# A change to a kernel

A Trainium2 kernel in Tile. Each change is traced through the code before it is run; then its result is given, and at the end why.

## The inputs

From the reference program:

~~~python
D_MODEL = 1024
BATCH = 1
SEQ = 512
DEPTH = 2
MEM_LEN = 256
GRID_W = 64
CHUNK = 128
Q_BLOCK = 128
EPS = 1e-6
GM_GROUPS = 4
GM_GROUP_DIM = 128
GM_WIDTH = GM_GROUPS * GM_GROUP_DIM
HEAD_DIM = 64
N_Q_HEADS = 8
N_KV_HEADS = 2
Q_PER_KV = N_Q_HEADS // N_KV_HEADS
ATT_WIDTH = N_Q_HEADS * HEAD_DIM
KV_WIDTH = N_KV_HEADS * HEAD_DIM
ROPE_THETA = 10000.0
MIX_WIDTH = GM_WIDTH + ATT_WIDTH
IN_WIDTH = 2 * GM_WIDTH + ATT_WIDTH + 2 * KV_WIDTH
SPLITS = (GM_WIDTH, 2 * GM_WIDTH, 2 * GM_WIDTH + ATT_WIDTH, 2 * GM_WIDTH + ATT_WIDTH + KV_WIDTH)
X_HEADS = 4
X_HEAD_DIM = D_MODEL // X_HEADS
N_EXPERTS = 16
EC_FACTOR = 2
EXPERT_FF = 1024
kernel_name = 'hybrid_gmlp_gqa_ec_encoder'
_drawn_inputs = setup_inputs
def setup_inputs(seed: int = 0) -> dict:
    key = jax.random.key(seed)
    ks = jax.random.split(key, 24)
    def nrm(k, shape, scale):
        return jax.random.normal(k, shape, jnp.float32) * scale
    def gain(k, shape):
        return 1.0 + 0.05 * jax.random.normal(k, shape, jnp.float32)
    L, D = DEPTH, D_MODEL
    return {
        'x': nrm(ks[0], (BATCH, SEQ, D), 1.0),
        'mem': nrm(ks[1], (BATCH, MEM_LEN, D), 1.0),
        'mix_norm_g': gain(ks[2], (L, D)),
        'w_in': nrm(ks[3], (L, D, IN_WIDTH), D ** -0.5),
        'gm_v_norm_g': gain(ks[4], (L, GM_WIDTH)),
        'gm_w_s': nrm(ks[5], (L, GM_GROUPS, CHUNK, CHUNK), CHUNK ** -0.5),
        'gm_b_s': gain(ks[6], (L, GM_GROUPS, CHUNK)),
        'q_norm_g': gain(ks[7], (L, HEAD_DIM)),
        'k_norm_g': gain(ks[8], (L, HEAD_DIM)),
        'branch_norm_g': gain(ks[9], (L, 2, GM_WIDTH)),
        'w_out': nrm(ks[10], (L, MIX_WIDTH, D), MIX_WIDTH ** -0.5),
        'xattn_norm_g': gain(ks[11], (L, D)),
        'mem_norm_g': gain(ks[12], (D,)),
        'xattn_w_q': nrm(ks[13], (L, D, D), D ** -0.5),
        'xattn_w_kv': nrm(ks[14], (L, D, 2 * D), D ** -0.5),
        'xattn_w_o': nrm(ks[15], (L, D, D), D ** -0.5),
        'ffn_norm_g': gain(ks[16], (L, D)),
        'w_router': nrm(ks[17], (L, D, N_EXPERTS), D ** -0.5),
        'w_gate': nrm(ks[18], (L, N_EXPERTS, D, EXPERT_FF), D ** -0.5),
        'w_up': nrm(ks[19], (L, N_EXPERTS, D, EXPERT_FF), D ** -0.5),
        'w_down': nrm(ks[20], (L, N_EXPERTS, EXPERT_FF, D), EXPERT_FF ** -0.5),
        'final_norm_g': gain(ks[21], (D,)),
    }
def setup_inputs(seed=0):
    import zlib
    import numpy as np
    out = dict(_drawn_inputs(seed))
    spreads = {}
    factors = {'xattn_norm_g': 5.971, 'mem_norm_g': 5.861, 'ffn_norm_g': 2.703}
    for name, (base, spread) in spreads.items():
        noise = np.random.default_rng([zlib.crc32(name.encode()), seed]).standard_normal(out[name].shape)
        drawn = base * np.exp(spread * noise) if base else spread * noise
        out[name] = jnp.asarray(drawn.astype(out[name].dtype))
    for name, factor in factors.items():
        out[name] = (out[name] * factor).astype(out[name].dtype)
    return out
~~~

## The kernel

This version passes the check below. Parts that the changes do not touch are left out, as marked.

~~~python
import functools
import itertools
import math
from contextlib import ExitStack
import numpy as np
import concourse.bass as bass
import concourse.mybir as mybir
F32 = mybir.dt.float32
F32R = mybir.dt.float32r
I32 = mybir.dt.int32
BF16 = mybir.dt.bfloat16
AF = mybir.ActivationFunctionType
ALU = mybir.AluOpType
AX = mybir.AxisListType
PSUM = bass.MemoryType.PSUM
P = 128
D = 1024
S = 512
L = 2
M = 256
TT = S // P
KD = D // P
NE = 16
CAP = 64
FF = 1024
NH = 8
EPS = 1e-6
class Pieces:
    def __init__(self, t):
        self.t, self.i = t, 0
    def tile(self, shape, dt, name, tag):
        i, n = self.i, shape[1]
        self.i = (i + n) % self.t.shape[1]
        return self.t[:, i:i + n]
def build(tc, a, out):
# ... lines 36 to 38 left out
    def pool(stack, name, bufs=1, **kw):
        return stack.enter_context(tc.tile_pool(name=name, bufs=bufs, reuse_waits="tile", **kw))
    base = pool(es, "base")
    wk = pool(es, "wk", 2)
    RD, RM = 4, 15
    kvp = pool(es, "kvp", 2, side="right")
    KV_FROM = 3
    ring, spare, loads = [None], [False], [0]
    ps = ent(tc.tile_pool(name="ps", bufs=4, space=PSUM))
    def bank(tag):
        return ps.tile([P, 512], F32, name=tag, tag=tag, bufs=4 if tag == "acc" else 2)
    turn = [0]
    def bank2():
        turn[0] ^= 1
        return bank("ms"[turn[0]])
    def slot(shape, dt, nm):
        loads[0] += 1
        if spare[0] and loads[0] % 8 == 0:
            return kvp.tile(shape, dt, name=nm, tag="k")
        return ring[0].tile(shape, dt, name=nm, tag="w")
    def load(src, b, c):
        t = slot([P, b, c], F32, "w")
        nc.sync.dma_start(t, src)
        return t
    def split_ps(p, hi, lo, col=None):
        if col is None:
            first = nc.scalar.activation(hi, p, AF.Copy)
            nc.vector.tensor_tensor(lo, p, hi.bitcast(F32), op=ALU.subtract)
        else:
            first = nc.scalar.activation(hi, p, AF.Copy, scale=col)
            nc.vector.scalar_tensor_tensor(lo, p, col, hi.bitcast(F32), op0=ALU.mult, op1=ALU.subtract)
        return first
    def mm3(o, lh, ll, rh, rl, start, stop):
        nc.tensor.matmul(o, lh, rh, start=start, stop=False)
        nc.tensor.matmul(o, lh, rl, start=False, stop=False)
        nc.tensor.matmul(o, ll, rh, start=False, stop=stop)
    def sumsq(dst, src, n):
        j = wk.tile([P, 512], BF16, name="junk", bufs=1)
        return nc.scalar.activation(j[:, 0:n], src, AF.Square, accum_out=dst)
    def rstd_from(dst, ssq, n, more=None):
        sh = list(ssq.shape)
        w = max(math.prod(sh[1:]), TT)
        if len(sh) == 2:
            v, t = (wk.tile([P, w], F32, name=nm, tag=f"{nm}{w}")[:, 0:sh[1]] for nm in ("nv", "nt"))
        else:
            v, t = (wk.tile(sh, F32, name=nm, tag=f"{nm}{w}") for nm in ("nv", "nt"))
        vec = nc.vector
        if more is None:
            vec.tensor_scalar(v, ssq, n * EPS, None, op0=ALU.add)
        else:
            vec.scalar_tensor_tensor(v, ssq, n * EPS, more, op0=ALU.add, op1=ALU.add)
        y = dst.bitcast(I32)
        vec.tensor_scalar(y, v.bitcast(I32), 1, None, op0=ALU.arith_shift_right)
        vec.tensor_scalar(y, y, -1, 0x5F3759DF, op0=ALU.mult, op1=ALU.add)
        vec.tensor_tensor(t, dst, dst, op=ALU.mult)
        vec.tensor_tensor(t, t, v, op=ALU.mult)
        vec.scalar_tensor_tensor(t, t, -10 / 3, t, op0=ALU.add, op1=ALU.mult)
        vec.scalar_tensor_tensor(dst, t, 5.0, dst, op0=ALU.add, op1=ALU.mult)
        c = 3 / 8 * n ** 0.5
        vec.scalar_tensor_tensor(t, dst, -9 / 128 * c, dst, op0=ALU.mult, op1=ALU.mult)
        vec.tensor_tensor(t, t, v, op=ALU.mult)
        vec.scalar_tensor_tensor(dst, t, 1.5 * c, dst, op0=ALU.add, op1=ALU.mult)
    pe = [None]
    def warm(n, after):
        p = bank("acc")
        for _ in range(n):
            nosync(nc.tensor.matmul(p[:, 0:P], ident, ident, start=True, stop=True), after, "fills a wait")
    def x_stats():
        return (wk.tile([P, 2, TT], F32, name="ssq_x", tag="ssq_x"), wk.tile([P, TT], F32, name="r_x", tag="r_x"))
    def half_sumsq(ssq, t, half, src=None):
        return sumsq(ssq[:, half, t:t + 1], (x if src is None else src)[:, t, half * 512:(half + 1) * 512], 512)
    def tsl(t):
        return slice(t * P, (t + 1) * P)
    def nosync(after, before, why):
        tc.add_manual_dep(after.ins, before.ins.name,
                          mybir.DependencyInfo(mybir.DependencyClass.NoSync, mybir.DependencyReason.DATA), reason=why)
    WARM = (12, (2, 1, 1, 1, 1, 1, 1, 1), 4, 3)
    x = base.tile([P, TT, D], F32, name="x")
    xin = a["x"].rearrange("(t p) d -> p t d", p=P)
    nc.sync.dma_start(x[:, 0], xin[:, 0])
    ident = base.tile([P, P], F32, name="ident")
    nc.scalar.dma_start(ident, a["cst"][:, 0:P])
    cols = base.tile([P, 80], F32, name="cols")
    nc.scalar.dma_start(cols, a["cols"])
    rkc = base.tile([P, P + 1], F32, name="rkc")
    earlier, slots = rkc[:, 0:P], rkc[:, P:]
    wrt = base.tile([P, L, KD, NE], F32, name="wrt")
    ones = base.tile([P, 1], F32, name="ones")
    nc.vector.memset(ones, 1.0)
    ones_b = base.tile([P, 64], BF16, name="ones_b")
    nc.vector.memset(ones_b, 1.0)
    C_MIX, C_XAT, C_FFN, C_BR, C_MEM, C_BS = 0, 16, 32, 48, 64, 72
    def col(base_, l, k):
        return cols[:, base_ + l * 8 + k:base_ + l * 8 + k + 1]
    def x_transposed(hs, t, halves=(0, 1), tag=None):
        for half in halves:
            p = bank(tag) if tag else bank2()
            for kk in range(4):
                k = half * 4 + kk
                nc.tensor.transpose(p[:, tsl(kk)], x[:, t, tsl(k)], ident)
            p3 = p.rearrange("p (k s) -> p k s", k=4)
            last = split_ps(p3, hs[half][0][:, :, tsl(t)], hs[half][1][:, :, tsl(t)])
        return last
    def aT_tiles(aTp):
        return [(aTp.tile([P, 4, S], F32R, name="ah", tag="aT"), aTp.tile([P, 4, S], F32R, name="al", tag="aT"))
                for _ in range(2)]
    def stream(wp, src, c0, width, gain=None):
        kp = 2048 // width
        n = 512 // width
        v = src.rearrange("(k p) c -> p k c", p=P)
        nk = v.shape[1]
        for k0 in range(0, nk, kp):
            wt = load(v[:, k0:k0 + kp, c0:c0 + width], kp, width)
            yield from split_w(wp, wt, k0, gain)
    def split_sb(src, hi, lo, eng):
        nc.scalar.activation(hi, src, AF.Copy)
        eng.tensor_tensor(lo, src, hi.bitcast(F32), op=ALU.subtract)
    def split_w(wp, wt, k0, gain=None, eng=None):
        kp, width = wt.shape[1], wt.shape[2]
        n = 512 // width
        for s0 in range(0, kp, n):
            hi = wp.tile([P, n, width], F32R, name="wh", tag="wh")
            lo = wp.tile([P, n, width], F32R, name="wl", tag="wl")
# ... lines 162 to 168 left out
    def tok_group(wp, tag, aT, src, c0, width, evac, gain=None, post=None, mids=(), by=None, parts=None):
        mids = list(mids)
        banks = [bank(tag) if tag else bank2() for _ in range(TT)]
        nk = src.shape[0] // P
        def mm(part, t):
            for k, wh, wl in part:
                h, lo = aT[k // 4]
                mm3(banks[t][:, 0:width], h[:, k % 4, tsl(t)], lo[:, k % 4, tsl(t)], wh, wl, k == 0, k == nk - 1)
        held = []
        for part in parts or stream(wp, src, c0, width, gain):
            if post is not None and part[-1][0] >= nk - 2 * len(part):
                held += part
                if part[-1][0] < nk - 1:
                    continue
                part = held
                for t in range(TT + 1):
                    if t < TT:
                        mm(part, t)
                        evac(t, banks[t][:, 0:width])
                    if t > 0:
                        post(t - 1)
                return
            for one in part:
                for t in range(TT):
                    mm([one], t)
            if mids:
                for _ in range(-(-len(mids) // ((by or nk - 2) - part[-1][0]))):
                    mids.pop(0)()
        for t in range(TT):
            evac(t, banks[t][:, 0:width])
    mem_src = a["mem"].rearrange("(t p) d -> p t d", p=P)
    def kv_tiles():
        spare[0] = False
        return kvp.tile([P, KD, M], F32, name="KT", tag="k"), kvp.tile([P, 2, D], F32, name="V", tag="k")
    rm = base.tile([P, 2], F32, name="rm")
    def mem_transposed(mem, mTh, mTl, first):
        if first:
            ssm = wk.tile([P, 2, 2], F32, name="ssm")
            for t in range(2):
                for half in range(2):
                    half_sumsq(ssm, t, half, mem)
            rstd_from(rm, ssm[:, 0], D, ssm[:, 1])
        for t in range(2):
            nc.vector.tensor_scalar(mem[:, t], mem[:, t], rm[:, t:t + 1], None, op0=ALU.mult)
        for k2 in range(KD // 2):
            p = bank2()
            for i in range(2):
                for t in range(2):
                    nc.tensor.transpose(p[:, tsl(i * 2 + t)], mem[:, t, tsl(2 * k2 + i)], ident)
            for i in range(2):
                k = 2 * k2 + i
                split_ps(p[:, i * M:(i + 1) * M], mTh[:, k], mTl[:, k], col(C_MEM, 0, k))
    def kv_stream(wp, l, q):
        return stream(wp, a["xattn_w_kv"][l], q * 512, 512)
    def k_group(wp, n, mTs, KT, parts):
        ac = [bank("acc") for _ in range(4)]
        for part in parts:
            for k, wh, wl in part:
                for c in range(4):
                    mm3(ac[c][:, 0:M], wh[:, tsl(c)], wl[:, tsl(c)], mTs[0][:, k], mTs[1][:, k], k == 0, k == KD - 1)
        for c in range(4):
            nc.scalar.copy(KT[:, n * 4 + c], ac[c][:, 0:M])
    def v_group(wp, n, mTs, V, parts):
        ac = [bank("acc") for _ in range(2)]
        for part in parts:
            for k, wh, wl in part:
                for c in range(2):
                    mm3(ac[c], mTs[0][:, k, tsl(c)], mTs[1][:, k, tsl(c)], wh, wl, k == 0, k == KD - 1)
        for c in range(2):
            nc.scalar.copy(V[:, c, n * 512:(n + 1) * 512], ac[c])
    class Final:
        def __init__(self):
            (a01, self.r), (b01, _) = x_stats(), x_stats()
            self.ssq = [a01[:, 0], a01[:, 1], b01[:, 0], b01[:, 1]]
            o = [slot([P, 2, D], F32, "o") for _ in range(2)]
            self.o = [o[t // 2][:, t % 2] for t in range(TT)]
        def load_gain(self):
            self.fg = slot([P, D], F32, "fg")
            nc.sync.dma_start(self.fg, a["fg"])
        def added(self, c0, cw, t):
            i = (0, 512, 768).index(c0)
            sumsq(self.ssq[i][:, t:t + 1], x[:, t, c0:c0 + cw], cw)
            if i == 2 and t in (0, TT - 1):
                self.scale(0 if t == 0 else 1, t + 1)
        def scale(self, t0, t1):
            if t0 == 0:
                for t in range(2):
                    nc.gpsimd.tensor_tensor(self.o[t][:, 0:768], x[:, t, 0:768], self.fg[:, 0:768], op=ALU.mult)
            ts = slice(t0, t1)
            s01 = self.ssq[3][:, ts]
            nc.vector.tensor_tensor(s01, self.ssq[0][:, ts], self.ssq[1][:, ts], op=ALU.add)
            rstd_from(self.r[:, ts], s01, D, self.ssq[2][:, ts])
            for t in range(t0, t1):
# ... lines 262 to 266 left out
                nc.sync.dma_start(out.rearrange("(t p) d -> p t d", p=P)[:, t], o)
    for l in range(L):
        dense = ExitStack()
        wps = ExitStack()
        wp = pool(wps, f"wp{l}", 3)
        aTp = pool(dense, f"aT{l}", 4)
        s2 = ExitStack()
        ring[0] = pool(s2, f"ringd{l}", RD, side="right")
        atp = pool(s2, f"atp{l}", 2)
        s1 = ExitStack()
        at = pool(s1, f"at{l}")
        hT = aT_tiles(aTp)
        ssq, rx = x_stats()
        kv_w = [load(a["w_in"][l].rearrange("(k p) c -> p k c", p=P)[:, 0:4, 1536:1792], 4, 256)]
        if l == 0:
            for t in range(1, TT):
                nc.sync.dma_start(x[:, t], xin[:, t])
        kv_w.append(load(a["w_in"][l].rearrange("(k p) c -> p k c", p=P)[:, 4:8, 1536:1792], 4, 256))
        if l == 0:
            nc.scalar.dma_start(rkc, a["cst"][:, P:])
            nc.scalar.dma_start(wrt, a["wrt"])
            nc.gpsimd.tensor_tensor(wrt, wrt, cols[:, C_FFN:C_FFN + 16].rearrange("p (l k) -> p l k", l=L)[:, :, :, None]
                                    .broadcast_to([P, L, KD, NE]), op=ALU.mult)
        rows = at.tile([P, 768], F32, name="rows")
        nc.sync.dma_start(rows, a["rows"][:, l])
        wsT = at.tile([P, 4, P], F32, name="wsT")
        nc.sync.dma_start(wsT, a["wsT"][:, l * 4:(l + 1) * 4])
        rp = at.tile([P, 2, 2, TT, 64], F32, name="rp")
        for i in range(2):
            nc.sync.dma_start(rp[:, i], a["rope"])
        for i in range(2):
            for j in range(2):
                o0 = 512 + (2 * i + j) * 64
                nc.gpsimd.tensor_tensor(rp[:, i, j], rp[:, i, j],
                                        rows[:, None, o0:o0 + 64].broadcast_to([P, TT, 64]), op=ALU.mult)
        w_in = a["w_in"][l]
        gmix = (C_MIX, l)
        qd = at.tile([P, TT, 8, 64], F32, name="qd", tag="qd")
        kd = at.tile([P, TT, 2, 64], F32, name="kd")
        vv = at.tile([P, TT, P], F32, name="vv")
        sq = wk.tile([P, TT, 10], F32, name="sq")
        def qk_in(src, dst, nh, i, t, ssq):
            r = rx[:, t:t + 1]
            s3 = src.rearrange("p (h d) -> p h d", h=nh)
            raw = at.tile([P, 8, 64], F32, name="raw", tag="rj", bufs=3)[:, 0:nh]
            nc.scalar.activation(raw, s3, AF.Copy, scale=r)
            j = at.tile([P, 8, 64], F32, name="rj", tag="rj", bufs=3)[:, 0:nh]
            nc.scalar.activation(j, s3, AF.Square, scale=r)
            nc.vector.scalar_tensor_tensor(dst, s3, r, rp[:, i, 0, t][:, None, :].broadcast_to([P, nh, 64]),
                                           op0=ALU.mult, op1=ALU.mult)
            nc.vector.tensor_reduce(ssq, j, axis=AX.X, op=ALU.add)
            t1 = at.tile([P, 8, 64], F32, name="rt", tag="rj", bufs=3)[:, 0:nh]
            s4 = raw.rearrange("p h (i two) -> p h i two", two=2)
            t4 = t1.rearrange("p h (i two) -> p h i two", two=2)
            st4 = rp[:, i, 1, t].rearrange("p (i two) -> p i two", two=2)
            for o in range(2):
                nc.gpsimd.tensor_tensor(t4[:, :, :, o], s4[:, :, :, 1 - o],
                                        st4[:, None, :, o].broadcast_to([P, nh, 32]), op=ALU.mult)
            nc.vector.tensor_tensor(dst, dst, t1, op=ALU.add)
        def kv_evac(t, b):
            qk_in(b[:, 0:P], kd[:, t], 2, 1, t, sq[:, t, 8:10])
            nc.scalar.activation(vv[:, t], b[:, P:M], AF.Copy, scale=rx[:, t:t + 1])
        banks = [bank2() for _ in range(TT)]
        parts = [[], []]
        def kv_mm(half, t):
            if t == 0:
                for part in split_w(wp, kv_w[half], half * 4, gmix):
                    parts[half] += part
            for k, wh, wl in parts[half]:
                h, lo = hT[half]
                mm3(banks[t][:, 0:256], h[:, k % 4, tsl(t)], lo[:, k % 4, tsl(t)], wh, wl, k == 0, k == KD - 1)
        seq = [(half, t) for half in range(2) for t in range(TT)]
        for i in range(len(seq) + 2):
            if i < len(seq):
                last = x_transposed(hT, seq[i][1], (seq[i][0],), "acc")
            if i >= 2:
                kv_mm(*seq[i - 2])
        for half, t in seq:
            nosync(half_sumsq(ssq, t, half), last, "after the transposed tokens")
        rstd_from(rx, ssq[:, 0], D, ssq[:, 1])
        for t in range(TT):
            kv_evac(t, banks[t][:, 0:256])
        def pair_transposed(src, h):
            p = bank("m")
            for t in range(TT):
                nc.tensor.transpose(p[:, tsl(t)], src[:, t, h:h + 2].rearrange("p h d -> p (h d)"), ident)
            return p
        HALF = (slice(0, 64), slice(64, P))
        ks = []
        def k_scaled():
            rk = wk.tile([P, TT, 2], F32, name="rk")
            rstd_from(rk, sq[:, :, 8:10], 64)
            nc.vector.tensor_tensor(kd, kd, rk[:, :, :, None].broadcast_to([P, TT, 2, 64]), op=ALU.mult)
        kp = []
        def k_stack(i):
            if i == 0:
                kp.append(pair_transposed(kd, 0))
            p, own, other = kp[0], HALF[i], HALF[1 - i]
            kh = at.tile([P, S], F32R, name="kh", bufs=2)
            kl = at.tile([P, S], F32R, name="kl", bufs=2)
            split_ps(p[own], kh[own], kl[own])
            nc.scalar.activation(kh[other], p[own], AF.Copy)
            nc.vector.tensor_tensor(kl[other], p[own], kh[own].bitcast(F32), op=ALU.subtract)
            ks.append((kh, kl))
        def rest():
            pass
# ... lines 373 to 375 left out
        qsc = wk.tile([P, TT, 8], F32, name="qsc")
        rstd_from(qsc, sq[:, :, 0:8], 64)
        nqsc = wk.tile([P, TT, 8], F32, name="nqsc")
        nc.vector.tensor_scalar(nqsc, qsc, -0.125, None, op0=ALU.mult)
        nc.vector.tensor_scalar(qsc, qsc, 0.125, None, op0=ALU.mult)
        ath = atp.tile([P, 4, S], F32R, name="ath", tag="a2")
        atl = atp.tile([P, 4, S], F32R, name="atl", tag="a2")
        sqs = at.tile([P, S], F32, name="sqs")
        last_exp = [None]
        def q_stack(h):
            p = pair_transposed(qd, h)
            both = []
            for i in range(2):
                own, other = HALF[i], HALF[1 - i]
                qs = at.tile([P, S], F32R, name="qs", bufs=3)
                nc.scalar.activation(qs[own], p[own], AF.Copy)
                nc.vector.tensor_tensor(qs[other], p[own], qs[own].bitcast(F32), op=ALU.subtract)
                both.append(qs)
            return both
        def probs(h, qs, t):
# ... lines 396 to 399 left out
            m = wk.tile([P, 1], F32, name="m", bufs=4)
            nc.vector.tensor_reduce(m, s, axis=AX.X, op=ALU.max)
            nb = wk.tile([P, 1], F32, name="nb", bufs=4)
            nc.vector.tensor_tensor(nb, m, nqsc[:, t, h:h + 1], op=ALU.mult)
            pt = at.tile([P, S], F32, name="P", bufs=7)
            rs = wk.tile([P, 1], F32, name="rs", bufs=4)
            last_exp[0] = nc.scalar.activation(pt, s, AF.Exp, bias=nb, scale=qsc[:, t, h:h + 1], accum_out=rs)
            ri = wk.tile([P, 1], F32, name="ri", bufs=4)
# ... lines 408 to 410 left out
        def p_transposed(Ps, kt):
            p = bank("m")
            for t in range(TT):
                nc.tensor.transpose(p[:, tsl(t)], Ps[t][:, tsl(kt)], ident)
            o = at.tile([P, S], F32, name="PT", bufs=5)
            nc.scalar.copy(o, p)
            return o
        def pv_step(pv, hp, kt, pair):
            kvh = hp // 2
            for i in range(2):
                nc.tensor.matmul(pv[i * 64:(i + 1) * 64], vv[:, kt, kvh * 64:(kvh + 1) * 64], pair[i],
                                 start=kt == 0, stop=kt == TT - 1)
        def pv_out(pv, hp):
            if hp == 0:
                nc.scalar.activation(sqs, pv, AF.Square)
            else:
                sqt = at.tile([P, S], F32, name="sqt", tag="rj", bufs=3)
                nc.scalar.activation(sqt, pv, AF.Square)
                nc.gpsimd.tensor_tensor(sqs, sqs, sqt, op=ALU.add)
            split_ps(pv, ath[:, hp], atl[:, hp], col(C_BR, l, 4 + hp))
# ... lines 431 to 449 left out
        v = at.tile([P, TT, S], F32, name="v")
        u = at.tile([P, TT, S], F32, name="u", tag="qd")
        ssv = wk.tile([P, TT], F32, name="ssv")
        tok_group(wp, "acc", hT, w_in, 512, 512,
                  lambda t, b: nc.vector.tensor_scalar(v[:, t], b, rx[:, t:t + 1], None, op0=ALU.mult), gmix)
        def gelu(dst, src, **kw):
            g = nc.scalar.activation(dst, src, AF.Gelu_apprx_tanh, **kw)
            nosync(g, last_exp, "one table switch")
# ... lines 458 to 461 left out
        rv = wk.tile([P, TT], F32, name="rv")
# ... lines 463 to 466 left out
        r_at = wk.tile([P, TT], F32, name="r_at")
# ... lines 468 to 471 left out
        def out_proj(tag, pair, r0, n, r, **kw):
            def evac(t, b):
                xs_ = x[:, t, n * 512:(n + 1) * 512]
                nc.vector.scalar_tensor_tensor(xs_, b, r[:, t:t + 1], xs_, op0=ALU.mult, op1=ALU.add)
            tok_group(wp, tag, [pair], a["w_out"][l][r0:r0 + 512], n * 512, 512, evac, **kw)
        ssg = wk.tile([P, TT], F32, name="ssg")
        r_gm = wk.tile([P, TT], F32, name="r_gm")
        gmh = aTp.tile([P, 4, S], F32R, name="gmh", tag="aT")
        gml = aTp.tile([P, 4, S], F32R, name="gml", tag="aT")
# ... lines 481 to 498 left out
        if l == 0:
            mTs = [atp.tile([P, KD, M], F32R, name="mT", tag="a2") for _ in range(2)]
            mem_transposed(load(mem_src, 2, D), *mTs, first=True)
            KT, V = kv_tiles()
# ... lines 503 to 505 left out
        hT = [(aTp.tile([P, 4, S], F32R, name="ah", tag="aT"), aTp.tile([P, 4, S], F32R, name="al", tag="aT")),
              (xb.tile([P, 4, S], F32R, name="ah1", tag="ah1"), xb.tile([P, 4, S], F32R, name="al1", tag="al1"))]
        ssq, rx = x_stats()
        def x1_done(half):
            def f(t):
                x_transposed(hT, t, (half,))
                half_sumsq(ssq, t, half)
            return f
# ... lines 514 to 516 left out
        xsc = wk.tile([P, TT], F32, name="xsc")
        nc.vector.tensor_scalar(xsc, rx, 1.0 / 16.0, None, op0=ALU.mult)
        nxsc = wk.tile([P, TT], F32, name="nxsc")
# ... lines 520 to 523 left out
        qh = xb.tile([P, KD, S], F32R, name="qh")
        ql = xb.tile([P, KD, S], F32R, name="ql")
        def q_group(n):
            ac = [bank("acc") for _ in range(4)]
            for part in stream(wp, a["xattn_w_q"][l], n * 512, 512, (C_XAT, l)):
                for k, wh, wl in part:
                    h, lo = hT[k // 4]
                    for c in range(4):
                        mm3(ac[c], wh[:, tsl(c)], wl[:, tsl(c)], h[:, k % 4], lo[:, k % 4], k == 0, k == KD - 1)
            for c in range(4):
                split_ps(ac[c], qh[:, n * 4 + c], ql[:, n * 4 + c])
        def scores(hp):
            Ps, kk = [], []
            for i in range(2):
                h = 2 * hp + i
                hi = xb.tile([P, 2, M], F32R, name="kh", bufs=2)
                lo = xb.tile([P, 2, M], F32R, name="kl", bufs=2)
                split_ps(KT[:, 2 * h:2 * h + 2], hi, lo)
                kk.append((hi, lo))
            for t in range(TT):
                s = bank("s")
                for i in range(2):
                    h = 2 * hp + i
                    for c in range(2):
                        mm3(s[:, i * M:(i + 1) * M], qh[:, 2 * h + c, tsl(t)], ql[:, 2 * h + c, tsl(t)],
                            kk[i][0][:, c], kk[i][1][:, c], c == 0, c == 1)
                m = wk.tile([P, 2], F32, name="m2", bufs=4)
                nc.vector.tensor_reduce(m, s.rearrange("p (i m) -> p i m", i=2), axis=AX.X, op=ALU.max)
                nb = wk.tile([P, 2], F32, name="nb2", bufs=4)
                nc.vector.tensor_scalar(nb, m, nxsc[:, t:t + 1], None, op0=ALU.mult)
                pt = xb.tile([P, 2, M], F32, name="P", bufs=8)
                rs = wk.tile([P, 2], F32, name="rs2", bufs=4)
# ... lines 556 to 558 left out
                ri = wk.tile([P, 2], F32, name="ri2", bufs=4)
# ... lines 560 to 572 left out
        for hp, Ps in ((0, P0), (1, P1)):
            oh = aTp.tile([P, 4, S], F32R, name="oh", tag="aT")
            ol = aTp.tile([P, 4, S], F32R, name="ol", tag="aT")
            for i in range(2):
                h = 2 * hp + i
                Vh = xb.tile([P, 2, M], F32R, name="Vh", tag="kh", bufs=2)
                Vl = xb.tile([P, 2, M], F32R, name="Vl", tag="kl", bufs=2)
                split_ps(V[:, :, h * M:(h + 1) * M], Vh, Vl)
                PT = []
                pp = xb.tile([P, 4, S], F32R, name="PT4", tag=("ah1", "al1")[i])
                for mt in range(2):
                    p = bank("m")
                    for t in range(TT):
                        nc.tensor.transpose(p[:, tsl(t)], Ps[t][:, i, tsl(mt)], ident)
                    ph, pl = pp[:, 2 * mt], pp[:, 2 * mt + 1]
                    split_ps(p, ph, pl)
                    PT.append((ph, pl))
                for c in range(2):
                    o = bank("acc")
                    for mt in range(2):
                        mm3(o, Vh[:, mt, tsl(c)], Vl[:, mt, tsl(c)], PT[mt][0], PT[mt][1], mt == 0, mt == 1)
                    split_ps(o, oh[:, 2 * i + c], ol[:, 2 * i + c])
            oT.append((oh, ol))
        s3.close()
        s2.close()
        rst = ExitStack()
        ring[0] = pool(rst, f"ringm{l}", RM, side="right")
        spare[0] = True
        def o_evac(n):
            def f(t, b):
                xs_ = x[:, t, n * 512:(n + 1) * 512]
                nc.vector.tensor_tensor(xs_, b, xs_, op=ALU.add)
            return f
        tok_group(wp, "acc", oT, a["xattn_w_o"][l], 0, 512, o_evac(0))
        ssq, rx = x_stats()
        plg = [None, None]
        lgA = wk.tile([P, TT, NE], F32, name="lgA", bufs=1)
        xt2 = pool(dense, f"x2t{l}", 2)
        x2t = {}
        def x2_transposed(t, half):
            p = bank2()
            for kk in range(4):
                nc.tensor.transpose(p[:, tsl(kk)], x[:, t, tsl(half * 4 + kk)], ident)
            half_sumsq(ssq, t, half)
            x2t[t, half] = xt2.tile([P, 4, P], F32, name="x2t")
            nc.scalar.copy(x2t[t, half], p.rearrange("p (k s) -> p k s", k=4))
        def x2_logits(t, half):
            if t == 0:
                plg[half] = bank("s")
            o = plg[half][:, t * NE:(t + 1) * NE]
            for kk in range(4):
                pe[0] = nc.tensor.matmul(o, x2t[t, half][:, kk], wrt[:, l, half * 4 + kk], start=kk == 0, stop=kk == 3)
            if half == 0 and t == TT - 1:
                nc.scalar.copy(lgA, plg[0][:, 0:TT * NE].rearrange("p (t e) -> p t e", t=TT))
        def x2_done(t):
            x2_transposed(t, 1)
            if t > 0:
                x2_logits(t - 1, 1)
        mids = [(0, 0), (0, 1), (1, 0), (0, 2), (1, 1), (0, 3), (1, 2), (1, 3)]
        tok_group(wp, "acc", oT, a["xattn_w_o"][l], 512, 512, o_evac(1), post=x2_done,
                  mids=[functools.partial((x2_transposed, x2_logits)[f], t, 0) for f, t in mids])
        x2_logits(TT - 1, 1)
        dense.close()
        wps.close()
        mo = ExitStack()
        ext = pool(mo, f"ext{l}", 2)
        mp = pool(mo, f"mo{l}")
        lg = mp.tile([P, TT, NE], F32, name="lg", tag="hs0")
        sm = wk.tile([P, TT], F32, name="sm")
        aff = mp.tile([P, TT, NE // 2, 3], F32, name="aff")
        def bc(v):
            return v[:, :, None].broadcast_to([P, TT, NE])
        rstd_from(rx, ssq[:, 0], D, ssq[:, 1])
        nc.vector.tensor_tensor(lg, plg[1][:, 0:TT * NE].rearrange("p (t e) -> p t e", t=TT), lgA, op=ALU.add)
        nc.vector.tensor_reduce(sm, lg, axis=AX.X, op=ALU.max)
        nc.vector.tensor_tensor(lg, lg, bc(sm), op=ALU.subtract)
        nc.vector.tensor_tensor(lg, lg, bc(rx), op=ALU.mult)
        nc.scalar.activation(lg, lg, AF.Exp)
        nc.vector.tensor_reduce(sm, lg, axis=AX.X, op=ALU.add)
        nc.vector.reciprocal(sm, sm)
        nc.vector.tensor_tensor(aff[:, :, :, 1:3], lg.rearrange("p t (r e) -> p t r e", e=2),
                                sm[:, :, None, None].broadcast_to([P, TT, NE // 2, 2]), op=ALU.mult)
        nc.gpsimd.tensor_copy(aff[:, :, :, 0:1], rx[:, :, None, None].broadcast_to([P, TT, NE // 2, 1]))
        last_row = [None]
        cnt, oSs = {}, {}
        def rank_rows(pr):
            ab = [mp.tile([P, S], F32, name="ab", tag=f"hs{e}") for e in range(2)]
            for e in range(2):
                p = bank2()
                for t in range(TT):
                    pe[0] = nc.tensor.transpose(p[:, tsl(t)], aff[:, t, pr, 1 + e:2 + e].broadcast_to([P, P]), ident)
                last_row[0] = nc.scalar.copy(ab[e], p)
                if e == 0:
                    first = p
            return ab + [first]
        def rank_compare(pr, e, ab):
            res = []
            for j in range(TT):
                src = ab[2] if pr == 0 and e == 0 and j == 0 else ab[e]
                c = mp.tile([P, S + P], BF16, name="cmp", bufs=4)
                own = aff[:, j, pr, 1 + e:2 + e]
# ... lines 674 to 677 left out
                if pr == 0 and e == 0 and j < 3:
                    if j == 0:
                        tie = mp.tile([P, 3, P], BF16, name="tie", tag="xkl", bufs=2)
                        for i in range(3):
                            nc.gpsimd.tensor_scalar(tie[:, i], ab[e][:, tsl(i)], aff[:, i, pr, 1 + e:2 + e], None,
                                                    op0=ALU.is_equal)
                        nc.gpsimd.tensor_tensor(tie, tie, earlier[:, None, :].broadcast_to([P, 3, P]), op=ALU.mult)
                    res.append((c[:, 0:S], tie[:, j]))
                else:
                    nc.vector.scalar_tensor_tensor(c[:, S:], ab[e][:, tsl(j)], own, earlier,
                                                   op0=ALU.is_equal, op1=ALU.mult)
                    res.append((c[:, 0:S], c[:, S:]))
            return res
        def rank_count(pr, e, cs, fill=()):
            if e == 0:
                cnt[pr] = bank2()
            o = cnt[pr][e * 64:(e + 1) * 64]
            for j, (c, _) in enumerate(cs):
                if fill:
                    warm(fill[e * 4 + j], pe[0])
                pe[0] = nc.tensor.matmul(o, ones_b, c, start=j == 0, stop=False)
            for j, (_, c) in enumerate(cs):
                pe[0] = nc.tensor.matmul(o[:, tsl(j)], ones_b, c, start=False, stop=j == TT - 1)
            if e == 1:
                oSs[pr] = mp.tile([P, S], F32R, name="oS", bufs=2)
# ... lines 703 to 707 left out
        def wload(src, e, k0, c0, cw=512, kw=4):
            if not xs and c0 > 0 and k0 == 4 and e % 2 and src is not wd_:
                t = ext.tile([P, 4, 512], F32, name="w", tag="x")
                nc.sync.dma_start(t, src[e].rearrange("(k p) c -> p k c", p=P)[:, k0:k0 + 4, c0:c0 + cw])
                return t
            return load(src[e].rearrange("(k p) c -> p k c", p=P)[:, k0:k0 + kw, c0:c0 + cw], kw, cw)
        rsl = mp.tile([P, 8], F32, name="rsl")
        gx = mp.tile([P, 8], F32, name="gx")
        def slot_scalars(pr, oG):
            p = bank2()
            for t in range(TT):
                nc.tensor.matmul(p[:, 0:3], oG[:, t].bitcast(F32), aff[:, t, pr], start=t == 0, stop=t == TT - 1)
            nc.vector.tensor_copy(rsl[:, pr:pr + 1], p[:, 0:1])
            for e in range(2):
                sl = slice(e * 64, (e + 1) * 64)
                nc.vector.tensor_copy(gx[sl, pr:pr + 1], p[sl, 1 + e:2 + e])
        def gather(pr, src):
            oG = mp.tile([P, TT, P], F32R, name="oG")
            p = bank2()
            for t in range(TT):
                pe[0] = nc.tensor.transpose(p[:, tsl(t)], oSs[pr][:, tsl(t)].bitcast(F32), ident)
            for h in range(2 if pr == 0 else 1):
                h2 = slice(h * 2, TT if pr else (h + 1) * 2)
                nc.scalar.copy(oG[:, h2], p.rearrange("p (t s) -> p t s", t=TT)[:, h2])
            if pr == 0:
                warm(WARM[3], pe[0])
            xT = mp.tile([P, KD, P], F32, name="xT")
            def step(c):
                f = slice(c * M, (c + 1) * M)
                p = bank2()
                for t0 in (0, 2):
                    xkh = mp.tile([P, 2, M], F32R, name="xkh", bufs=2)
                    xkl = mp.tile([P, 2, M], F32R, name="xkl", bufs=2)
# ... lines 741 to 746 left out
                xg = mp.tile([P, M], F32, name="xg")
                nc.scalar.copy(xg, p[:, 0:M])
                return xg
            def turned(c, xg):
                p = bank2()
                for i in range(2):
                    nc.tensor.transpose(p[:, tsl(i)], xg[:, tsl(i)], ident)
                g2 = cols[:, C_FFN + l * 8 + 2 * c:C_FFN + l * 8 + 2 * c + 2]
                nc.vector.tensor_tensor(xT[:, 2 * c:2 * c + 2], p[:, 0:M].rearrange("p (i s) -> p i s", i=2),
                                        g2[:, :, None].broadcast_to([P, 2, P]), op=ALU.mult)
# ... lines 757 to 765 left out
        for pr in range(NE // 2):
# ... lines 767 to 771 left out
            def later(i, f, *args):
                todo[i].append(functools.partial(f, *args))
# ... lines 774 to 782 left out
            def between(i):
                for f in todo[i]:
                    f()
            hTs = [None, None]
            def hidden(n, ga, ua):
                hs = mp.tile([P, 512], F32, name="hs", tag=f"hs{n}")
                nc.scalar.activation(hs, ga, AF.Silu, scale=rs1)
                nc.vector.scalar_tensor_tensor(hs, ua, rs1, hs, op0=ALU.mult, op1=ALU.mult)
                return hs
            def hidden_transposed(n, hs):
                p = bank2()
                for j in range(4):
                    nc.tensor.transpose(p[:, tsl(j)], hs[:, tsl(j)], ident)
                hTs[n] = mp.tile([P, 4, P], F32, name=f"hT{n}")
                nc.vector.tensor_copy(hTs[n], p.rearrange("p (j s) -> p j s", j=4))
            def scatter(c0, cw, y):
                yh = mp.tile([P, 512], F32R, name="yh", tag="xkh", bufs=2)[:, 0:cw]
                yl = mp.tile([P, 512], F32R, name="yl", tag="xkl", bufs=2)[:, 0:cw]
                split_ps(y, yh, yl, gx[:, pr:pr + 1])
                def add():
                    for t in range(TT):
                        o = bank2()[:, 0:cw]
                        nc.tensor.matmul(o, oSs[pr][:, tsl(t)], yh, start=True, stop=False)
                        nc.tensor.matmul(o, oSs[pr][:, tsl(t)], yl, start=False, stop=True)
                        xs_ = x[:, t, c0:c0 + cw]
                        nc.vector.tensor_tensor(xs_, o, xs_, op=ALU.add)
                        if final is not None:
                            final.added(c0, cw, t)
                return add
            hss = []
            for n in range(2):
                acc = [bank("acc") for _ in range(2)]
                for k0 in (0, 4):
                    ws = {(gi, e): wload(src, ee[e], k0, n * 512) for e in range(2) for gi, src in enumerate((wg_, wu_))}
                    if pr == 0 and n == 0:
                        step(k0 // 2)
                    for gi in range(2):
                        for k in range(k0, k0 + 4):
                            if pr == 0 and n == 0 and gi == 0 and k == k0 + 1:
                                step(k0 // 2 + 1)
                            for e in range(2):
                                nc.tensor.matmul(acc[gi][e * 64:(e + 1) * 64], xT[:, k, e * 64:(e + 1) * 64],
                                                 ws[gi, e][:, k - k0], start=k == 0, stop=k == KD - 1)
                    if n == 1 and k0 == 0:
                        hidden_transposed(0, hss[0])
                    between(2 * n + k0 // 4)
                    if pr == 0 and n == 0 and k0 == 4:
                        slot_scalars(0, oG)
                    if pr == 0 and n == 1 and k0 == 4:
                        for i in range(2):
                            xs.append(ext.tile([P, 2, D], F32, name="xs", tag="x"))
                            nc.scalar.copy(xs[i], x[:, 2 * i:2 * i + 2])
                hss.append(hidden(n, *acc))
            parts = ((0, 512), (512, 512)) if q < NE // 2 else ((0, 512), (512, 256), (768, 256))
            final = Final() if q == NE // 2 and l + 1 == L else None
            for n, (c0, cw) in enumerate(parts):
                y = bank("acc")[:, 0:cw]
                for k0, kw in ((0, 4), (4, 4)) if n < 2 else ((0, 4), (4, 2), (6, 2)):
                    wd = [wload(wd_, ee[e], k0, c0, cw, kw) for e in range(2)]
                    for k in range(k0, k0 + kw):
                        for e in range(2):
                            nc.tensor.matmul(y[e * 64:(e + 1) * 64], hTs[k // 4][:, k % 4, e * 64:(e + 1) * 64],
                                             wd[e][:, k - k0], start=k == 0, stop=k == KD - 1)
                    if n == 0 and k0 == 0:
                        hidden_transposed(1, hss[1])
                    if n < 2:
                        between(4 + 2 * n + k0 // 4)
                    if n > 0 and k0 == 0:
                        add()
                if final is not None and n + 1 == len(parts):
                    final.load_gain()
                add = scatter(c0, cw, y)
            add()
            between(8)
            if gg:
                oG, xT, step = gg
            if l + 1 < L and KV_FROM <= pr < KV_FROM + 4:
                n = pr - KV_FROM
                if n == 0:
                    mTs = [slot([P, KD, M], F32R, "mT") for _ in range(2)]
                    kvw = Pieces(slot([P, 4, 512], F32R, "wkv"))
                    KT, V = kv_tiles()
# ... lines 865 to 869 left out
    es.close()
_BIG = ("w_in", "w_out", "xattn_w_q", "xattn_w_kv", "xattn_w_o", "w_gate", "w_up", "w_down")
def host_arrays(inp):
    f = np.float32
    g = {k: np.asarray(v) for k, v in inp.items()}
    arr = {k: np.ascontiguousarray(g[k]) for k in _BIG}
    arr["x"] = np.ascontiguousarray(g["x"].reshape(S, D))
    arr["mem"] = np.ascontiguousarray(g["mem"].reshape(M, D))
    def cols(v):
        return v.reshape(-1, P).T
    arr["cols"] = np.ascontiguousarray(np.concatenate(
        [cols(g["mix_norm_g"]), cols(g["xattn_norm_g"]), cols(g["ffn_norm_g"]), cols(g["branch_norm_g"]),
         cols(g["mem_norm_g"]), cols(g["gm_b_s"])], axis=1))
    qk = []
    for l in range(L):
        for v in (g["q_norm_g"][l], g["k_norm_g"][l]):
            qk += [v, v.reshape(32, 2)[:, ::-1].reshape(64)]
    row = np.stack([np.concatenate([g["gm_v_norm_g"][l]] + qk[4 * l:4 * l + 4]) for l in range(L)])
    arr["rows"] = np.ascontiguousarray(np.broadcast_to(row, (P,) + row.shape))
    arr["fg"] = np.ascontiguousarray(np.broadcast_to(g["final_norm_g"], (P, D)))
    arr["wsT"] = np.ascontiguousarray(g["gm_w_s"].transpose(3, 0, 1, 2).reshape(P, L * 4, P))
    arr["wrt"] = np.ascontiguousarray(g["w_router"].reshape(L, KD, P, NE).transpose(2, 0, 1, 3))
    t = np.arange(S)
    fr = np.exp((-math.log(10000.0) * np.arange(16, dtype=f) / f(16)).astype(f)).astype(f)
    ang = np.concatenate([(t // 64).astype(f)[:, None] * fr, (t % 64).astype(f)[:, None] * fr], axis=1)
    c, s = np.cos(ang).astype(f), np.sin(ang).astype(f)
    c2 = np.repeat(c, 2, axis=1)
    s2 = np.stack([-s, s], axis=-1).reshape(S, 64)
    rope = np.stack([c2, s2]).reshape(2, TT, P, 64).transpose(2, 0, 1, 3)
    arr["rope"] = np.ascontiguousarray(rope.astype(f))
    arr["cst"] = np.concatenate([np.eye(P, dtype=f), np.triu(np.ones((P, P), f), 1),
                                 (np.arange(P, dtype=f) % CAP)[:, None]], axis=1)
    return arr
def kernel(**inputs):
    import concourse.bacc as bacc
    import concourse.tile as tile
    from concourse.bass_utils import run_bass_kernel_spmd
    arr = host_arrays(inputs)
    nc = bacc.Bacc("TRN2", target_bir_lowering=False, num_devices=1)
    a = {k: nc.dram_tensor("i_" + k, v.shape, mybir.dt.from_np(v.dtype), kind="ExternalInput").ap()
         for k, v in arr.items()}
    out = nc.dram_tensor("o_x", (S, D), F32, kind="ExternalOutput").ap()
    with tile.TileContext(nc) as tc:
        build(tc, a, out)
    r = run_bass_kernel_spmd(nc, [{"i_" + k: v for k, v in arr.items()}], core_ids=[0])
    return r.results[0]["o_x"].reshape(1, S, D)
~~~

## The check

Each version is built for the chip and then run in the instruction-level simulator with its race detector on. The run must end, and the outputs must be finite and agree with the reference within bounds. A version can fail by a data race, a semaphore race, a deadlock, NaN or inf, wrong values, a read of memory that it has not written, or a refusal by the build. The simulator fills memory that was never written with NaN and refuses most reads of bytes that still belong to an earlier tile. Tile gives a tile its slot at its first write; tiles of one tag take their slots in the order in which the code first writes them, while other ready work may be reordered; a deadlock over slots is found when the kernel is built.

## Change 1, to the kernel above

~~~diff
--- before.py
+++ after.py
@@ -122,7 +122,8 @@
     nc.scalar.dma_start(cols, a["cols"])
     rkc = base.tile([P, P + 1], F32, name="rkc")
     earlier, slots = rkc[:, 0:P], rkc[:, P:]
-    wrt = base.tile([P, L, KD, NE], F32, name="wrt")
+    wrt = base.tile([P, KD, L * NE], F32, name="wrt")
+    sel = base.tile([P, L, NE], F32, name="sel")
     ones = base.tile([P, 1], F32, name="ones")
     nc.vector.memset(ones, 1.0)
     ones_b = base.tile([P, 64], BF16, name="ones_b")
@@ -285,8 +286,11 @@
         if l == 0:
             nc.scalar.dma_start(rkc, a["cst"][:, P:])
             nc.scalar.dma_start(wrt, a["wrt"])
-            nc.gpsimd.tensor_tensor(wrt, wrt, cols[:, C_FFN:C_FFN + 16].rearrange("p (l k) -> p l k", l=L)[:, :, :, None]
-                                    .broadcast_to([P, L, KD, NE]), op=ALU.mult)
+            nc.scalar.dma_start(sel, a["sel"])
+            wr4 = wrt.rearrange("p k (l e) -> p l k e", l=L)
+            for i in range(L):
+                nc.gpsimd.tensor_tensor(wr4[:, i], wr4[:, i], cols[:, C_FFN + 8 * i:C_FFN + 8 * i + 8][:, :, None]
+                                        .broadcast_to([P, KD, NE]), op=ALU.mult)
         rows = at.tile([P, 768], F32, name="rows")
         nc.sync.dma_start(rows, a["rows"][:, l])
         wsT = at.tile([P, 4, P], F32, name="wsT")
@@ -605,25 +609,27 @@
             return f
         tok_group(wp, "acc", oT, a["xattn_w_o"][l], 0, 512, o_evac(0))
         ssq, rx = x_stats()
-        plg = [None, None]
+        plg, pl = bank("s"), bank("s")
+        pl = pl[:, 0:2 * TT * NE].rearrange("p (h t e) -> p h t e", h=2, t=TT)
         lgA = wk.tile([P, TT, NE], F32, name="lgA", bufs=1)
         xt2 = pool(dense, f"x2t{l}", 2)
         x2t = {}
         def x2_transposed(t, half):
-            p = bank2()
+            p = bank("m")
             for kk in range(4):
                 nc.tensor.transpose(p[:, tsl(kk)], x[:, t, tsl(half * 4 + kk)], ident)
             half_sumsq(ssq, t, half)
             x2t[t, half] = xt2.tile([P, 4, P], F32, name="x2t")
             nc.scalar.copy(x2t[t, half], p.rearrange("p (k s) -> p k s", k=4))
         def x2_logits(t, half):
-            if t == 0:
-                plg[half] = bank("s")
-            o = plg[half][:, t * NE:(t + 1) * NE]
             for kk in range(4):
-                pe[0] = nc.tensor.matmul(o, x2t[t, half][:, kk], wrt[:, l, half * 4 + kk], start=kk == 0, stop=kk == 3)
+                nc.tensor.matmul(plg[kk * 32:(kk + 1) * 32, tsl(t)], wrt[:, half * 4 + kk], x2t[t, half][:, kk],
+                                 start=True, stop=True)
+            part = xt2.tile([P, P], F32, name="lgp", bufs=1)
+            nc.scalar.copy(part, plg[:, tsl(t)])
+            pe[0] = nc.tensor.matmul(pl[:, half, t], part, sel[:, l], start=True, stop=True)
             if half == 0 and t == TT - 1:
-                nc.scalar.copy(lgA, plg[0][:, 0:TT * NE].rearrange("p (t e) -> p t e", t=TT))
+                nc.scalar.copy(lgA, pl[:, 0])
         def x2_done(t):
             x2_transposed(t, 1)
             if t > 0:
@@ -643,7 +649,7 @@
         def bc(v):
             return v[:, :, None].broadcast_to([P, TT, NE])
         rstd_from(rx, ssq[:, 0], D, ssq[:, 1])
-        nc.vector.tensor_tensor(lg, plg[1][:, 0:TT * NE].rearrange("p (t e) -> p t e", t=TT), lgA, op=ALU.add)
+        nc.vector.tensor_tensor(lg, pl[:, 1], lgA, op=ALU.add)
         nc.vector.tensor_reduce(sm, lg, axis=AX.X, op=ALU.max)
         nc.vector.tensor_tensor(lg, lg, bc(sm), op=ALU.subtract)
         nc.vector.tensor_tensor(lg, lg, bc(rx), op=ALU.mult)
@@ -888,7 +894,8 @@
     arr["rows"] = np.ascontiguousarray(np.broadcast_to(row, (P,) + row.shape))
     arr["fg"] = np.ascontiguousarray(np.broadcast_to(g["final_norm_g"], (P, D)))
     arr["wsT"] = np.ascontiguousarray(g["gm_w_s"].transpose(3, 0, 1, 2).reshape(P, L * 4, P))
-    arr["wrt"] = np.ascontiguousarray(g["w_router"].reshape(L, KD, P, NE).transpose(2, 0, 1, 3))
+    arr["wrt"] = np.ascontiguousarray(g["w_router"].reshape(L, KD, P, NE).transpose(2, 1, 0, 3).reshape(P, KD, L * NE))
+    arr["sel"] = np.ascontiguousarray(np.tile(np.eye(32, dtype=f), (4, 1)).reshape(P, L, NE))
     t = np.arange(S)
     fr = np.exp((-math.log(10000.0) * np.arange(16, dtype=f) / f(16)).astype(f)).astype(f)
     ang = np.concatenate([(t // 64).astype(f)[:, None] * fr, (t % 64).astype(f)[:, None] * fr], axis=1)
~~~

### Trace

**Step 1, the hunks.**
- Base: `wrt` becomes `[P, KD, L*NE]`, the same 1024 B per partition. New `sel` `[P, L, NE]`, 128 B.
- Prologue, l == 0: a DMA into `sel`, and the gain multiply becomes two GpSimd instructions over view `wr4`.
- Router: `plg, pl = bank("s"), bank("s")`; `x2_transposed` takes `bank("m")`; logits go through four 32-partition matmuls, a copy into new tile `lgp` (512 B, bufs=1 in `xt2`), and a matmul with `sel`; `lgA` is copied from `pl[:, 0]`.
- Epilogue: `lg` reads `pl[:, 1]`.
- Host: `wrt` reordered, `sel` added.

**Step 2, host layout of `wrt`.** `reshape(L, KD, P, NE).transpose(2, 1, 0, 3)` gives (P, KD, L, NE), then (P, 8, 32). Column l*16+e of block k is the weight of layer l, expert e, row k*128+p. The tile and the DRAM tensor have the same shape, so the DMA matches.

**Step 3, the gain.** `wr4` is `p l k e`; `wr4[:, i]` is [P, 8, 16] with steps 32 and 1. The other input is `cols[:, 32 + 8*i : 40 + 8*i]`, column k broadcast over e. For i = 0, k = 0 it is column 32; for i = 1, k = 7 it is column 47. That equals the old `(l k)` split of columns 32 to 47. Both operands are in SBUF, legal for GpSimd. Output and first input are the same view, as an elementwise in-place product. The second instruction touches other columns. The DMA write precedes both and Tile orders it by its tracked dependencies. Closed.

**Step 4, `sel`.** `np.tile(np.eye(32), (4, 1))` is (128, 32); row r has a one at column r % 32. Reshaped, `sel[r, l, e] = 1` iff r % 32 == l*16 + e. `f` is `np.float32`, defined at the top of `host_arrays`. `kernel` makes a DRAM tensor for every key, so `a["sel"]` exists. It is written at l == 0 before the first read, and lives in `base`, so layer 1 reads the same bytes.

**Step 5, the first matmuls.** Operands: stationary `wrt[:, half*4+kk]` is [128, 32], moving `x2t[t, half][:, kk]` is [128, 128]. Output is [32, 128].
- half 0, t 0, kk 0: partitions 0:32, columns 0:128.
- half 0, t 2, kk 1: partitions 32:64, columns 256:384.
- half 1, t 3, kk 3: partitions 96:128, columns 384:512.

Is partition 96 a legal output start? The Trainium skill's TensorE page allows column tiles at 0/32/64/96 and places outputs at PSUM partitions `32j:32j+32`. All four use full 128 rows, so the row-tile collision between TensorE writes does not arise. Whether the builder has a narrower check on the start partition is not visible in the printed lines.

**Step 6, written bits.** Each matmul has `start=True, stop=True`. On the Trainium skill's PSUM page the clear covers the bank in the written quadrants, bits only, data kept. kk = 1 leaves quadrant 0 alone. At t = 1, kk = 0 clears the bits of columns 0:128 in quadrant 0, but their data stands, and nothing later accumulates there. In `pl`, each [128, 16] output is a single start/stop matmul; (1, 3) clears bits of (1, 0) without changing its data. No group stays open across another start. Closed.

**Step 7, arithmetic.** `part` is [128 = (kk, l', e'), 128 tokens]. `matmul(pl[:, half, t], part, sel[:, l])` gives tokens by e: sum over kk of row kk*32 + l*16 + e. That is the half-logit of layer l. The other layer's rows meet zeros, and they are finite. `pl[:, 0]` plus `pl[:, 1]` gives all eight blocks; shapes are [P, 4, 16], like `lgA` and `lg`. Everything is F32; only the summation order changes.

**Step 8, bank tags.** "s" has two slots; `plg` and `pl` hold both until their last readers. Does anything between need a third? `tok_group` takes "acc", `x2_transposed` takes "m", and `x2_logits` takes none. First writes: `plg` at the first of the four matmuls, `pl` after the copy, the order of the code. Older "s" tiles in `scores` have readers that need neither. The next "s" request in the printed lines is in `rank_rows` through `bank2`, after `lg` has read `pl`. Had `x2_transposed` kept `bank2`, every second call would wait for a held slot; `bank("m")` avoids that. The eight removed calls per layer are even, so `turn` keeps its parity.

**Step 9, slots of `xt2`.** The `mids` order T0 T1 L0 T2 L1 T3 L2 L3 keeps at most two `x2t` live; in `x2_done`, T1 precedes L0, again two. `lgp` has one slot: copy t+1 waits for the `sel` matmul of t, which stands earlier on TensorE. The plg matmuls of t+1 do not need `lgp`. No cycle.

**Step 10, bank conflicts.** ScalarE reads `plg[:, tsl(t)]` while TensorE may want to write columns of t+1 in the same bank. Tile serializes same-bank accesses of two engines within a tensor. The same holds for the `lgA` copy against the first write of `pl[:, 1, 0]`. Ordered.

**Step 11, names.** `pl` is also bound by `ph, pl = pp[...]`, earlier in each layer. The rebinding to the bank comes after, and no printed line rebinds it before `lg`. `part` is local to `x2_logits`.

**Step 12, space.** Router phase, bytes per partition: base 16384 + 512 + 320 + 544 + 1024 + 128 + 32 + 128 + 32 = 19104; `kvp` 16384; `ringm` 15*8192 = 122880; `aT` 32768; `wp` 3*2*2048 = 12288; `xt2` 4096 + 512 = 4608. Sum 208032. The printed `wk` tiles, padded to 32 B, come to about 4672: `junk` 1024, statistics and softmax scalars the rest. Total 212704 against about 208 KiB, so a few hundred bytes at most remain. The expert phase: 19104 + 16384 + 122880 + 4672 + `ext` 16384 + printed `mp` 33216 = 212640, again a few hundred bytes at most remaining. It fits on printed tiles, but tiles in left-out lines could alter it; the exact limit is given only as about 208 KiB.

**Step 13, weighing.** No wrong index, unordered access or slot cycle was found. The riskiest new access is the pair of banks held in "s", closed by `p = bank("m")`. Remaining risks are the narrow space and a builder check on the output at partition 96; neither is shown to fail. The forecast is a pass.

Verdict before the run: it passes the check (chance of passing: 73 in 100).

### Result

The version passed the check.

## Why change 1 passed

A near version deadlocked:

~~~text
DeadlockException: Deadlock detected!
Tile w_4240 (needed by I-4241, InstDMACopy from kernel.py::61) is waiting for a slot of tag 'k' of pool 'kvp' (bufs=2); all of that tag's slots are held by w_3875, w_4081.
Tile s_3698 (needed by I-3699, InstMatmult from kernel.py::619) is waiting for a slot of tag 's' (without tag= or offset=, a tile's tag is its name) of pool 'ps' (bufs=2); all of that tag's slots are held by s_3460, s_3461.
Tile xs_4150 (needed by I-4151, InstTensorCopy from kernel.py::837) is waiting for a slot of tag 'x' of pool 'ext0' (bufs=2); all of that tag's slots are held by w_4122, w_4124.
[cut]
~~~

From that version to this one:

~~~diff
--- before.py
+++ after.py
@@ -610,10 +610,11 @@
         tok_group(wp, "acc", oT, a["xattn_w_o"][l], 0, 512, o_evac(0))
         ssq, rx = x_stats()
-        plg = bank("s")
-        pl = bank2()[:, 0:TT * NE].rearrange("p (t e) -> p t e", t=TT)
+        plg, pl = bank("s"), bank("s")
+        pl = pl[:, 0:2 * TT * NE].rearrange("p (h t e) -> p h t e", h=2, t=TT)
+        lgA = wk.tile([P, TT, NE], F32, name="lgA", bufs=1)
         xt2 = pool(dense, f"x2t{l}", 2)
         x2t = {}
         def x2_transposed(t, half):
-            p = bank2()
+            p = bank("m")
             for kk in range(4):
                 nc.tensor.transpose(p[:, tsl(kk)], x[:, t, tsl(half * 4 + kk)], ident)
@@ -624,9 +625,10 @@
             for kk in range(4):
                 nc.tensor.matmul(plg[kk * 32:(kk + 1) * 32, tsl(t)], wrt[:, half * 4 + kk], x2t[t, half][:, kk],
-                                 start=half == 0, stop=half == 1)
-            if half == 1:
-                part = xt2.tile([P, P], F32, name="lgp", bufs=1)
-                nc.scalar.copy(part, plg[:, tsl(t)])
-                pe[0] = nc.tensor.matmul(pl[:, t], part, sel[:, l], start=True, stop=True)
+                                 start=True, stop=True)
+            part = xt2.tile([P, P], F32, name="lgp", bufs=1)
+            nc.scalar.copy(part, plg[:, tsl(t)])
+            pe[0] = nc.tensor.matmul(pl[:, half, t], part, sel[:, l], start=True, stop=True)
+            if half == 0 and t == TT - 1:
+                nc.scalar.copy(lgA, pl[:, 0])
         def x2_done(t):
             x2_transposed(t, 1)
@@ -648,6 +650,7 @@
             return v[:, :, None].broadcast_to([P, TT, NE])
         rstd_from(rx, ssq[:, 0], D, ssq[:, 1])
-        nc.vector.tensor_reduce(sm, pl, axis=AX.X, op=ALU.max)
-        nc.vector.tensor_tensor(lg, pl, bc(sm), op=ALU.subtract)
+        nc.vector.tensor_tensor(lg, pl[:, 1], lgA, op=ALU.add)
+        nc.vector.tensor_reduce(sm, lg, axis=AX.X, op=ALU.max)
+        nc.vector.tensor_tensor(lg, lg, bc(sm), op=ALU.subtract)
         nc.vector.tensor_tensor(lg, lg, bc(rx), op=ALU.mult)
         nc.scalar.activation(lg, lg, AF.Exp)
~~~

The place most exposed is the supply of "s" banks. The tag has two slots: `bufs=4 if tag == "acc" else 2`. `plg, pl = bank("s"), bank("s")` asks for both, and each holds its slot from its first write. `plg` is written by every `x2_logits` call and `pl` is read last by the epilogue, so neither slot is freed while the transposes that feed the logits are still to come. `p = bank("m")` in `x2_transposed` keeps those transposes off "s", so the code asks for no third "s" tile until `pl` has been read.

The near version kept `p = bank2()` there, which alternates "m" and "s", and took `pl` from `bank2()`. Its message shows `s_3698`, needed by `InstMatmult`, waiting for tag 's' while `s_3460` and `s_3461` hold both slots. The reported line falls on the transpose in `x2_transposed`. The consecutive numbers are likely `plg` and `pl`, with `bank2()` having landed on "s". The logits that would let the two banks go need that transpose, so the wait closes a cycle. The waits for 'k' and 'x' are likely consequences further on.

The deciding rule, two slots held until their last access, comes from the code and the message. The build gave no program.

The trace in hindsight. Step 8 decided it: it counted both "s" slots as held and named the kind of failure that the near version met, "Had `x2_transposed` kept `bank2`, every second call would wait for a held slot". Its "every second call" is too strong: a slot is given at the first write, and T0 and T1 both stand before the first write of `plg`, so whichever of them fell on "s" would not have waited; only a later call would. The sums of step 12 recount to 212704 and 212640 bytes against about 208 KiB, leaving a few hundred bytes at most. The pass settles its doubt about left-out tiles, and step 5's doubt about a builder check on an output starting at partition 96, for this build and simulator only; neither was run on a chip.

To carry over. When a change holds one more PSUM bank of a tag across a loop, count that tag's slots against every bank requested inside the loop, including those that an alternating helper such as `bank2` takes from the same tag.
